# A change to a kernel

A Trainium2 kernel in raw Bass. Each change is traced through the code before it is run; then its result is given, and at the end why.

## The inputs

From the reference program:

~~~python
D_MODEL = 1024
BATCH = 1
SEQ = 1024
DEPTH = 1
MIX_WIDTH = D_MODEL
ATTN_WIDTH = MIX_WIDTH // 2
RET_WIDTH = MIX_WIDTH - ATTN_WIDTH
HEAD_DIM = 64
N_Q_HEADS = ATTN_WIDTH // HEAD_DIM
N_KV_HEADS = 2
GQA_GROUP = N_Q_HEADS // N_KV_HEADS
WINDOW = 128
BLOCK = 128
RET_HEADS = 4
RET_DK = RET_WIDTH // RET_HEADS
RET_DV = RET_WIDTH // RET_HEADS
CHUNK = 128
D_FF = 4 * D_MODEL
EPS = 1e-6
NEG_INF = -1e30
IN_SPLITS = (ATTN_WIDTH, N_KV_HEADS * HEAD_DIM, N_KV_HEADS * HEAD_DIM, RET_HEADS * RET_DK, RET_HEADS * RET_DK, RET_HEADS * RET_DV, RET_WIDTH)
IN_WIDTH = ATTN_WIDTH + 2 * N_KV_HEADS * HEAD_DIM + 2 * RET_HEADS * RET_DK + RET_HEADS * RET_DV + RET_WIDTH
kernel_name = 'hybrid_swa_sink_retention_adaln_block'
_drawn_inputs = setup_inputs
def setup_inputs(seed: int = 0) -> dict:
    key = jax.random.key(seed)
    ks = jax.random.split(key, 14)
    f32 = jnp.float32
    def normal(k, shape, scale):
        return jax.random.normal(k, shape, f32) * scale
    return {
        'x': normal(ks[0], (BATCH, SEQ, D_MODEL), 1.0),
        'c': normal(ks[1], (BATCH, D_MODEL), 1.0),
        'norm1_g': 1.0 + normal(ks[2], (DEPTH, D_MODEL), 0.05),
        'norm2_g': 1.0 + normal(ks[3], (DEPTH, D_MODEL), 0.05),
        'w_ada': normal(ks[4], (DEPTH, D_MODEL, 6 * D_MODEL), 0.5 * D_MODEL ** -0.5),
        'b_ada': normal(ks[5], (DEPTH, 6 * D_MODEL), 0.02),
        'w_in': normal(ks[6], (DEPTH, D_MODEL, IN_WIDTH), D_MODEL ** -0.5),
        'q_norm_g': 1.0 + normal(ks[7], (DEPTH, HEAD_DIM), 0.05),
        'k_norm_g': 1.0 + normal(ks[8], (DEPTH, HEAD_DIM), 0.05),
        'sinks': normal(ks[9], (DEPTH, N_Q_HEADS), 0.5),
        'ret_norm_g': 1.0 + normal(ks[10], (DEPTH, RET_WIDTH), 0.05),
        'w_out': normal(ks[11], (DEPTH, MIX_WIDTH, D_MODEL), MIX_WIDTH ** -0.5),
        'w_mlp1': normal(ks[12], (DEPTH, D_MODEL, D_FF), D_MODEL ** -0.5),
        'w_mlp2': normal(ks[13], (DEPTH, D_FF, D_MODEL), D_FF ** -0.5),
    }
def setup_inputs(seed=0):
    import zlib
    import numpy as np
    out = dict(_drawn_inputs(seed))
    spreads = {}
    factors = {'norm1_g': 3.787,
     'q_norm_g': 8.0,
     'k_norm_g': 8.0,
     'sinks': 200.0,
     'ret_norm_g': 7.364,
     'norm2_g': 8.0}
    for name, (base, spread) in spreads.items():
        noise = np.random.default_rng([zlib.crc32(name.encode()), seed]).standard_normal(out[name].shape)
        drawn = base * np.exp(spread * noise) if base else spread * noise
        out[name] = __import__('jax').numpy.asarray(drawn.astype(out[name].dtype))
    for name, factor in factors.items():
        out[name] = (out[name] * factor).astype(out[name].dtype)
    return out
~~~

## The kernel

This version passes the check below. Parts that the changes do not touch are left out, as marked.

~~~python
from contextlib import ExitStack
import concourse.bass as bass
from concourse import mybir
F32 = mybir.dt.float32
F32R = mybir.dt.float32r
ALU = mybir.AluOpType
ACT = mybir.ActivationFunctionType
AX_X = mybir.AxisListType.X
P = 128
D = 1024
S = 1024
KT = D // P
NB = S // P
HALF = 512
HEAD = 64
NQ, NKV = 8, 2
GQA = NQ // NKV
RH = 4
FF = 4 * D
EPS = 1e-6
IN_W = 2816
TK, TV, TQ, RQ, RK, RG, RV = 0, 1, 2, 6, 10, 14, 18
# ... lines 23 to 36 stand in the diff
C_W = 1552
V_C, V_BADA, V_N1, V_N2, V_RET, V_QG, V_KG, V_ROWS = 0, 8, 56, 64, 72, 76, 77, 78
def shape_constants():
# ... lines 40 to 46 left out
    for h in range(RH):
        lg = np.log1p(-(2.0 ** (-5.0 - h)))
        rel = i[None, :] - i[:, None]
# ... lines 50 to 55 left out
def hybrid_layer(nc, x, c, norm1_g, norm2_g, w_ada, b_ada, w_in, q_norm_g, k_norm_g, sinks,
                 ret_norm_g, w_out, w_mlp1, w_mlp2, consts, x_spill, out):
    ctx = ExitStack()
    with ctx:
        KB = 1024
        BASE = 16512
        ACTS, REG, WTS, TMP = BASE, BASE + 64 * KB, BASE + 160 * KB, BASE + 184 * KB
        def at(name, shape, off, dt=F32):
            return nc.alloc_sbuf_tensor_at(name, [P] + shape, dt, offset=off)
        act_hi = at("act_hi", [KT, S], ACTS, F32R)
        act_lo = at("act_lo", [KT, S], ACTS + 32 * KB, F32R)
# ... lines 67 to 74 stand in the diff
        cst = at("cst", [C_W], TMP)
        small = {}
        o = TMP + C_W * 4
        for name, *shape in (("vec", V_ROWS), ("ct", KT), ("ada", 6 * KT), ("a1", KT), ("a2", KT), ("qg8", 1), ("eps", 1),
# ... lines 79 to 83 left out
        vec, ct, ada, a1, a2, qg8, eps, ss, sd8, rs8, sink, nsink = (
# ... lines 85 to 88 left out
        TMPB = o
# ... lines 90 to 108 left out
        inn0 = at("inn0", [RH, P], ACTS + 62 * KB)
        qd = at("qd", [RH, P], TMPB + 6 * KB)
        st = [at(f"st{i}", [RH, P], TMPB + (8 + 2 * i) * KB) for i in range(2)]
        onr = at("onr", [RH, P], TMPB + 12 * KB)
        rvl = at("rvl", [RH, P], TMPB + 14 * KB)
        wo_hi = at("wo_hi", [N_OUT, HK, P], REG + 32 * KB, F32R)
# ... lines 115 to 128 stand in the diff
        blk2 = cst[:, C_BLK + HEAD - 1:C_BLK + HEAD + 1]
        dist = cst[:, C_DIST:C_DIST + 2 * P]
        HALVES = [slice(0, HALF), slice(HALF, S)]
        def flat(ap):
# ... lines 133 to 140 stand in the diff
            return ctx.enter_context(nc.semaphore(name))
        s_cst, s_vrow, s_sink = sem("consts_loaded"), sem("vectors_loaded"), sem("sinks_loaded")
        s_c, s_id = sem("c_loaded"), sem("identity_loaded")
        s_xin = [sem(f"x_loaded_{n}") for n in range(NB)]
# ... lines 145 to 156 stand in the diff
        s_acc, s_adat, s_adar = sem("ada_partial_done"), sem("ada_turned"), sem("ada_banks_read")
        s_hn, s_v1, s_hi1, s_act1, s_act1p = (sem("x_over_rms"), sem("modulated"), sem("modulated_hi"),
                                              sem("modulated_lo_by_vector"), sem("modulated_lo_by_pool"))
        s_dve = sem("vector_step")
        s_sqb, s_qss, s_sdq, s_riq, s_qn = (sem("qk_squares"), sem("qk_sums"), sem("qk_sd"), sem("qk_rms_inverse"),
                                            sem("qk_normed"))
# ... lines 163 to 170 left out
        s_rt, s_rvn, s_kdn = sem("ret_kv_transposed"), sem("ret_v_natural"), sem("ret_k_natural")
        s_in, s_inn, s_qd = sem("inner_done"), sem("inner_decayed"), sem("q_decayed")
        s_o, s_kv, s_st = sem("ret_out_done"), sem("ret_kv_done"), sem("state_ready")
        s_var, s_rsd, s_nmr, s_on = sem("ret_var"), sem("ret_sd"), sem("ret_norm_terms"), sem("ret_normed")
        s_ot, s_rvl, s_rhi, s_rmix = sem("ret_transposed"), sem("ret_gated"), sem("ret_hi"), sem("ret_split")
# ... lines 176 to 192 stand in the diff
        def n_loads(t):
            return 2 if TQ <= t < TQ + GQA or T_A <= t < T_B else 1
        def loaded(t):
# ... lines 196 to 206 stand in the diff
        ADA_OPS = 2
        ADA_TURN = {KT * (j + 1) // ADA_OPS + 1: j for j in range(4)}
        assert max(ADA_TURN) < RV and NU == N_PROJ - T_ATT
# ... lines 210 to 213 left out
        def _(sp):
# ... lines 215 to 225 left out
            for j in (1, 0):
                sp.dma_start(wada1[KT - 1][:, j * D:(j + 1) * D],
                             w_ada[0, (KT - 1) * P:KT * P, j * D:(j + 1) * D]).then_inc(s_wada1[KT - j], 16)
            w_in_k = w_in[0].rearrange("(k p) n -> p k n", p=P)
            w_in_q = w_in[0][:, 0:NQ * HEAD].rearrange("(k p) (g n) -> p k g n", p=P, g=NKV)
# ... lines 231 to 237 stand in the diff
                wait(sp, s_wlo, t - 1)
                if TQ <= t < TQ + GQA:
                    for g in range(NKV):
                        col = (t - TQ) * HEAD
                        sp.dma_start(w_raw[:, t % 2, :, g * HEAD:(g + 1) * HEAD],
# ... lines 243 to 247 left out
                elif t < T_B:
                    for g in range(NKV):
                        sp.dma_start(w_raw[g * HEAD:(g + 1) * HEAD, t % 2, 0:HK, :],
                                     w_out_q[g][:, :, tokens(t - T_A)]).then_inc(s_raw[t % 2], 16)
                else:
# ... lines 253 to 270 stand in the diff
            pool.dma_start(vrow[V_N1:V_N1 + KT, :], norm1_g.rearrange("l (t p) -> (l t) p", p=P)).then_inc(s_vrow, 16)
# ... lines 272 to 329 left out
            for half in range(2):
                for m in range(KT):
                    u = half * KT + m
                    pool.wait_ge(s_sq2, u + 1)
                    if m:
                        pool.wait_ge(s_sqa, u)
# ... lines 336 to 352 stand in the diff
                        before(k)
# ... lines 354 to 368 stand in the diff
            pe.wait_ge(s_id, 16)
            pe.transpose(ps[:, 6, 0:KT], vrow[V_C:V_C + KT, :], cst[0:KT, C_ID:C_ID + KT]).then_inc(s_vt, 1)
            for n in range(NB + 1):
                if n < NB:
                    pe.wait_ge(s_xin[n], 16)
                    wait(pe, s_xt, n - 1)
                    for k in range(KT):
                        tr = pe.transpose(ps[:, 2 * (n % 2) + k // 4, tokens(k % 4)], xin[:, n % XS, tokens(k)], ident)
                    tr.then_inc(s_xtp, 1)
                if n:
# ... lines 379 to 382 left out
                    for k in range(KT):
                        mm = pe.matmul(ps[:, 4 + 2 * ((n - 1) % 2) + k // 4, tokens(k % 4)],
# ... lines 385 to 389 left out
            def ada_turn(j, bank):
                for m in range(KT):
                    tr = pe.transpose(ps[:, bank + m // 4, tokens(m % 4)],
# ... lines 393 to 415 left out
            def scores(n):
# ... lines 417 to 423 left out
                for p in range(GQA):
                    if p == 2:
                        wait(pe, s_ao, n)
                    for g in range(NKV):
                        rows = slice(g * HEAD, (g + 1) * HEAD)
                        mm = pe.matmul(ps[:, 4 + 2 * g + p // 2, (p % 2) * 256 + lo:(p % 2) * 256 + 256],
# ... lines 430 to 432 left out
            def probs_turn(n):
                pe.wait_ge(s_pn, 2 * n + 2)
                pe.wait_ge(s_adar, 2 + sum(T_ATT + 2 * n + 2 > t for t in ADA_TURN))
                for b in ((0, 1) if n else (1,)):
                    for g in range(NKV):
                        for p in range(GQA):
                            tr = pe.transpose(ps[:, 4 + 2 * b + g, tokens(p)], pr[g][:, p, b * P:(b + 1) * P], ident)
                tr.then_inc(s_pt, 1)
            def attend(n):
                pe.wait_ge(s_pe, n + 1)
                for b in ((0, 1) if n else (1,)):
                    for g in range(NKV):
                        mm = pe.matmul(ps[g * HEAD:(g + 1) * HEAD, 7, :], vnat[:, n - 1 + b, g * HEAD:(g + 1) * HEAD],
                                       prt[:, b, g, :], start=(b == 0 or n == 0), stop=(b == 1))
                mm.then_inc(s_pv, 1)
            pe.wait_ge(s_wlo, 2)
            pe.wait_ge(s_adar, 2)
            def unit_there(un):
                if un % 4 == 3:
# ... lines 452 to 458 stand in the diff
                        unit_there(KT + k)
                    if (t, k) == (1, 7):
                        pe.wait_ge(s_cst, 16)
                        k_sums()
                chain(ps[:, 2 * t + 1, :], t, act_hi, act_lo, HALVES[1], KT, 0, before).then_inc(s_mmp, 1)
            for t in range(2, N_PROJ):
                slot, u = t % 2, t - T_ATT
                pe.wait_ge(s_wlo, t + 1)
                pe.wait_ge(s_evp, t - 1)
                for half in range(2):
                    def before(k):
                        if (half, k) == (0, 4) and TQ < t <= T_ATT:
                            q_sums(t - 1)
                        if (half, k) == (0, 5) and t == TV + 2:
                            turn_v()
                        if (half, k) == (1, 4) and t in ADA_TURN:
                            j = ADA_TURN[t]
                            pe.wait_ge(s_acc, ACC1 + KT * (j + 1))
                            pe.wait_ge(s_vn, 1)
                            wait(pe, s_add, u + 1)
                            ada_turn(j, 6)
                        if (half, k) == (0, 4) and u >= 2 and u % 2 == 0:
                            probs_turn(u // 2 - 1)
                        if (half, k) == (1, 0) and u >= 2 and u % 2 == 0:
                            attend(u // 2 - 1)
                        if (half, k) == (1, 4) and u >= 0 and u % 2 == 0:
                            scores(u // 2)
                        if (t, half, k) == (N_PROJ - 1, 1, 7):
                            probs_turn(NB - 1)
# ... lines 488 to 538 left out
                def before(k):
                    if m == 0:
                        pe.wait_ge(s_amix, half * HK + k + 1)
# ... lines 542 to 565 left out
            for b in range(2 * N_OUT):
# ... lines 567 to 578 left out
                def before(k):
                    if (b, k) == (N_OUT + 1, 1):
                        x1_sums(0)
# ... lines 582 to 594 stand in the diff
                pe.wait_ge(s_act2, u + 1)
# ... lines 596 to 649 stand in the diff
            act.activation(ct[:, :], ps[:, 6, 0:KT], ACT.Silu).then_inc(s_ct, 1)
# ... lines 651 to 790 left out
            for b in range(2 * N_OUT):
# ... lines 792 to 798 left out
                act.activation(sq2[:, b % 2, :], x1t[:, m, HALVES[half]], ACT.Square).then_inc(s_sq2, 1)
                if b == N_OUT + 1:
                    norm2_sd(0)
                for _ in range(NORM2_UNITS.get(b, 0)):
                    norm2_hi()
# ... lines 804 to 851 stand in the diff
            def link(ins):
# ... lines 853 to 855 left out
            def split_lo(t, slot):
                ks = k_tiles(t)
                dve.wait_ge(s_whi, t + 1)
# ... lines 859 to 864 stand in the diff
                                  ALU.subtract).then_inc(s_wlo, 1)
            def split_next(t):
                split_lo(t + 1, (t + 1) % 2)
# ... lines 868 to 1108 left out
            for b in range(2 * N_OUT):
# ... lines 1110 to 1119 left out
                for _ in range(NORM2_UNITS.get(b, 0)):
                    norm2_unit()
            norm2_lo(KT - 1)
# ... lines 1123 to 1176 stand in the diff
    import numpy as np
# ... lines 1178 to 1192 left out
~~~

## The check

Each version is built for the chip and then run in the instruction-level simulator with its race detector on. The run must end, and the outputs must be finite and agree with the reference within bounds. A version can fail by a data race, a semaphore race, a deadlock, NaN or inf, wrong values, a read of memory that it has not written, or a refusal by the build. The simulator fills memory that was never written with NaN and refuses most reads of bytes that still belong to an earlier tile.

## Change 1, to the kernel above

~~~diff
--- before.py
+++ after.py
@@ -23,14 +23,18 @@
 N_PROJ = IN_W // P
 N_OUT = D // P
 XS = 4
-QUARTERS = 4
+CHUNKS = 8
+CF = FF // CHUNKS
+NP = KT // 2
 HK = KT // 2
 T_A = N_PROJ
 T_B = T_A + N_OUT
 T_M = T_B + N_OUT
-N_TILES = T_M + QUARTERS * 2 * KT
 SLOPES = [2.0 ** (-8.0 * (h + 1) / NQ) for h in range(NQ)]
 MASKED = 1e33
+UP_ORDER = (0, 2, 1, 3)
+B11, B21, T2, T1, T3, B22, NT4 = range(7)
+A11, A12, S2, S1, S3, S4, A22 = range(7)
 C_ID, C_BLK, C_DIST, C_DEC, C_QDEC, C_KDEC = 0, 128, 256, 512, 1024, 1536
 C_CHUNK = 1540
 C_SLOPE = 1544
@@ -67,8 +71,9 @@
         hn = at("hn", [KT, S], ACTS + 32 * KB)
         proj = at("proj", [N_PROJ, S], REG + 8 * KB)
         x1t = at("x1t", [KT, S], REG)
-        hid_hi = at("hid_hi", [KT, S], REG + 32 * KB, F32R)
-        hid_lo = at("hid_lo", [KT, S], REG + 64 * KB, F32R)
+        hb_hi = at("hb_hi", [7, 2, HALF], REG + 32 * KB, F32R)
+        hb_lo = at("hb_lo", [7, 2, HALF], REG + 60 * KB, F32R)
+        hb = at("hb", [7, 2, HALF], REG + 60 * KB)
         w_raw = at("w_raw", [2, KT, P], WTS)
         w_hi = at("w_hi", [2, KT, P], WTS + 8 * KB, F32R)
         w_lo = at("w_lo", [2, KT, P], WTS + 16 * KB, F32R)
@@ -115,14 +120,19 @@
         wo_lo = at("wo_lo", [N_OUT, HK, P], REG + 48 * KB, F32R)
         sq2 = at("sq2", [2, HALF], REG + 80 * KB)
         sqa = at("sqa", [2, HALF], REG + 84 * KB)
-        sd2 = at("sd2", [2, HALF], REG + 88 * KB)
-        rinv2 = at("rinv2", [2, HALF], REG + 92 * KB)
+        sd2 = at("sd2", [2, HALF], REG + 68 * KB)
+        rinv2 = at("rinv2", [2, HALF], REG + 72 * KB)
         ht2 = at("ht2", [2, HALF], REG + 64 * KB)
         ones = at("ones", [P], TMPB + 12 * KB)
-        rel = at("rel", [S], TMPB)
-        rsq = at("rsq", [S], TMPB + 4 * KB)
-        fin = at("fin", [S], TMPB + 8 * KB)
-        ost = [at("ost0", [NB, P], TMPB + 12 * KB), at("ost1", [NB, P], TMPB)]
+        rel = at("rel", [S], TMPB + 8 * KB)
+        b12 = at("b12", [HALF], TMPB + 12 * KB)
+        t1f = at("t1f", [HALF], TMPB + 14 * KB)
+        ost = [at(f"ost{m}", [NB, P], ACTS + 4 * m * KB) for m in range(KT)]
+        LO = (REG + 88 * KB, TMPB)
+        wm_hi = [at(f"wm_hi{s}", [14, P], WTS + (8 + 7 * s) * KB, F32R) for s in range(2)]
+        wm_lo = [at(f"wm_lo{s}", [14, P], LO[s], F32R) for s in range(2)]
+        wm_f = [at(f"wm_f{s}", [14, P], LO[s]) for s in range(2)]
+        raw_d = [at(f"raw_d{s}", [4, 2 * P], WTS + 4 * s * KB) for s in range(2)]
         ps = ctx.enter_context(nc.psum_tensor("ps", [P, 8, HALF], F32))
         ident = cst[:, C_ID:C_ID + P]
         blk = cst[:, C_BLK:C_BLK + P]
@@ -133,8 +143,6 @@
             return ap.rearrange("p a b -> p (a b)")
         def bank_pair(slot):
             return flat(ps[:, 2 * slot:2 * slot + 2, :])
-        def tile_of(tensor, m):
-            return flat(tensor[:, bass.ds(m, 1), :])
         def tokens(n):
             return slice(n * P, (n + 1) * P)
         def sem(name):
@@ -145,12 +153,12 @@
         s_wada1 = [sem(f"w_ada1_loaded_{k}") for k in range(KT + 1)]
         s_wada2 = [sem(f"w_ada2_loaded_{i}") for i in range(2)]
         s_raw = [sem("raw_loaded_0"), sem("raw_loaded_1")]
-        s_spill, s_out = sem("x_spilled"), [sem("out_stored_0"), sem("out_stored_1")]
+        s_spill, s_out = sem("x_spilled"), sem("out_stored")
         s_last = sem("last_tile_stored")
         s_back = [sem(f"x_back_{m}") for m in range(KT)]
         s_whi, s_wlo = sem("w_hi_ready"), sem("w_lo_ready")
-        s_mmp, s_mma, s_mmb, s_mmm = (sem(n) for n in ("proj_done", "out_a_done", "out_b_done", "mlp_done"))
-        s_evp, s_eva, s_evb, s_evm = (sem(n) for n in ("proj_stored", "out_a_added", "out_b_added", "mlp_evacuated"))
+        s_mmp, s_mma, s_mmb, s_mmm = (sem(n) for n in ("proj_done", "out_a_done", "out_b_done", "up_tile_done"))
+        s_evp, s_eva, s_evb, s_rel = (sem(n) for n in ("proj_stored", "out_a_added", "out_b_added", "relu_done"))
         s_vt, s_vec, s_ct = sem("vectors_transposed"), sem("vectors_ready"), sem("c_act_ready")
         s_xtp, s_xt, s_ssq, s_sd = sem("x_transposed"), sem("xt_ready"), sem("x_squares"), sem("x_sd")
         s_diag, s_hnp = sem("diag_ready"), sem("x_scaled_transposed")
@@ -176,17 +184,18 @@
         s_sq2, s_sqa, s_ss2, s_sd2 = sem("x1_squares"), sem("x1_squares_summed"), sem("x1_sums"), sem("x1_sd")
         s_ones = sem("ones_set")
         s_h2, s_hi2, s_act2 = sem("normed2"), sem("normed2_hi"), sem("normed2_split")
-        s_rsq, s_hih, s_hid = sem("relu_squared"), sem("hidden_hi"), sem("hidden_ready")
-        s_half, s_ftr, s_ost = sem("last_half_done"), sem("final_transposed"), sem("out_staged")
+        s_sq, s_t2, s_tt = sem("squares_written"), sem("t2_written"), sem("hidden_sums_written")
+        s_hib, s_hit, s_hid = sem("squares_hi"), sem("hidden_sums_hi"), sem("hidden_lo")
+        s_s = sem("weight_sums")
+        s_pd, s_evd = sem("down_product_done"), sem("down_product_added")
+        s_ftr, s_ost = sem("final_transposed"), sem("out_staged")
         out_t = out[0].rearrange("(b p) n -> p b n", p=P)
         block = ctx.enter_context(nc.Block())
         def wait(eng, s, v):
             if not isinstance(v, int) or v > 0:
                 eng.wait_ge(s, v)
-        def wait_used(eng, t, mlp=False):
-            if mlp or (isinstance(t, int) and t >= T_M):
-                eng.wait_ge(s_mmm, t - (T_M - 1))
-            elif t >= T_A:
+        def wait_used(eng, t):
+            if t >= T_A:
                 eng.wait_ge(s_mma, 3 if t == T_A else 2 * min(t - T_A + 1, N_OUT))
             elif t >= 0:
                 eng.wait_ge(s_mmp, t + 1)
@@ -196,11 +205,32 @@
             return 16 * sum(n_loads(v) for v in range(t % 2, t + 1, 2))
         def k_tiles(t):
             return HK if isinstance(t, int) and T_A <= t < T_M else KT
-        def pairs(eng, t0, n, step):
-            assert t0 >= T_M and t0 + 2 * n < N_TILES
-            with eng.Fori(0, n) as i:
-                for s in range(2):
-                    step(i * 2 + (t0 + s), s, i * 16 + loaded(t0 + s + 1))
+        LAST = CHUNKS - 1
+        def unit_used(eng, c, k, last=False):
+            if k <= 0 and not is_first(c):
+                eng.wait_ge(s_pd, c * 28 + 7 * k)
+            elif k <= 3 or (k == 4 and not last):
+                eng.wait_ge(s_mmm, c * 4 + (k + 1))
+            else:
+                eng.wait_ge(s_pd, c * 28 + 7 * (k - (3 if last else 4)))
+        def unit_loaded(eng, c, k):
+            eng.wait_ge(s_raw[k % 2], c * 64 + loaded(T_M + k))
+        def weight(c, k):
+            return c * 8 + (T_M + k + 1)
+        def block_of(tensor, b):
+            return tensor[:, 2 * b:2 * b + 2, :]
+        def chunks(eng, body):
+            body(0)
+            with eng.Fori(1, LAST) as c:
+                body(c)
+            body(LAST)
+        def is_first(c):
+            return isinstance(c, int) and c == 0
+        def is_last(c):
+            return isinstance(c, int) and c == LAST
+        X_BANK, W_BANK, Z_BANK = (4, 7), (5, 2), (6, 3)
+        DOWN = ((X_BANK, True, 0, 0), (W_BANK, True, 0, 0), (X_BANK, False, 0, 1), (Z_BANK, True, 1, 1), (X_BANK, False, 1, 1),
+                (Z_BANK, False, 0, 1), (X_BANK, False, 1, 0))
         ACC1 = KT + 1
         NU = NB * NKV
         T_ATT = TQ + GQA
@@ -231,7 +261,7 @@
             w_out_q = w_out[0][0:NQ * HEAD, :].rearrange("(g k d) n -> g d k n", g=NKV, k=GQA)
             w_out_r = w_out[0][NQ * HEAD:, :].rearrange("(k p) n -> p k n", p=P)
             w1_k = w_mlp1[0].rearrange("(k p) n -> p k n", p=P)
-            w2_k = w_mlp2[0].rearrange("(q k p) n -> p q k n", p=P, q=QUARTERS)
+            w2_k = w_mlp2[0].rearrange("(k p) n -> p k n", p=P)
             def load(slot, src, ks=KT):
                 sp.dma_start(w_raw[:, slot, 0:ks, :], src).then_inc(s_raw[slot], 16)
             for t in range(T_M):
@@ -253,18 +283,29 @@
                     load(t % 2, w_out_r[:, :, tokens(t - T_B)], HK)
                 if t == 1:
                     sp.dma_start(cst[:, C_BLK:], consts[:, C_BLK:]).then_inc(s_cst, 16)
-            for q in range(QUARTERS):
-                for first, src in ((T_M + q * 2 * KT, w1_k[:, :, q * D:(q + 1) * D]),
-                                   (T_M + (q * 2 + 1) * KT, w2_k[:, q, :, :])):
-                    with sp.Fori(0, KT // 2) as i:
-                        for s in range(2):
-                            sp.wait_ge(s_wlo, i * 2 + (first + s - 1))
-                            load(s, src[:, :, bass.ds(i * 2 * P + s * P, P)])
-            for half in range(2):
-                sp.wait_ge(s_ost, KT + half)
+            def load_up(c, k, chunk, f):
+                sp.wait_ge(s_wlo, weight(c, k) - 2)
+                sp.dma_start(w_raw[:, k % 2, :, :],
+                             w1_k[:, :, bass.ds(chunk * CF + f * P, P)]).then_inc(s_raw[k % 2], 16)
+            def load_down(c, k, p):
+                sp.wait_ge(s_wlo, weight(c, k) - 2)
+                sp.dma_start(raw_d[k % 2][:, :, :],
+                             w2_k[:, bass.ds(c * 4, 4), 2 * p * P:2 * (p + 1) * P]).then_inc(s_raw[k % 2], 16)
+            def loads(c):
+                for k in range(1, 4):
+                    load_up(c, k, c, UP_ORDER[k])
+                if not is_last(c):
+                    load_up(c, 4, c + 1, UP_ORDER[0])
+                for p in range(NP):
+                    load_down(c, p + (4 if is_last(c) else 5), p)
+            load_up(0, 0, 0, UP_ORDER[0])
+            chunks(sp, loads)
+            for i in range(4):
+                sp.wait_ge(s_ost, KT - 1 + i)
+                m, half = ((6, 0), (7, 1), (6, 1), (7, 0))[i]
                 blocks = slice(half * NB // 2, (half + 1) * NB // 2)
-                sp.dma_start(out_t[:, blocks, tokens(KT - 1)], ost[1][:, blocks, :]).then_inc(s_last, 16)
-            sp.wait_ge(s_last, 32)
+                sp.dma_start(out_t[:, blocks, tokens(m)], ost[m][:, blocks, :]).then_inc(s_last, 16)
+            sp.wait_ge(s_last, 64)
         @block.gpsimd
         def _(pool):
             pool.dma_start(vrow[V_BADA:V_BADA + 48, :], b_ada.rearrange("l (t p) -> (l t) p", p=P)).then_inc(s_vrow, 16)
@@ -336,17 +377,31 @@
                         pool.tensor_tensor(sqa[:, half, :], sqa[:, half, :], sq2[:, u % 2, :], ALU.add).then_inc(s_sqa, 1)
                     else:
                         pool.tensor_copy(sqa[:, half, :], sq2[:, u % 2, :]).then_inc(s_sqa, 1)
-            for m in range(KT - 1):
+            def weight_sums(c, k, p):
+                slot = k % 2
+                a = [[raw_d[slot][:, 2 * l:2 * l + 2, i * P:(i + 1) * P] for l in range(2)] for i in range(2)]
+                unit_loaded(pool, c, k)
+                unit_used(pool, c, k - 2, is_last(c))
+                pool.tensor_tensor(block_of(wm_f[slot], S1), a[1][0], a[1][1], ALU.add).then_inc(s_s, 1)
+                pool.wait_ge(s_s, c * 12 + (3 * p + 1))
+                pool.tensor_tensor(block_of(wm_f[slot], S2), block_of(wm_f[slot], S1), a[0][0], ALU.subtract).then_inc(s_s, 1)
+                pool.tensor_tensor(block_of(wm_f[slot], S3), a[0][0], a[1][0], ALU.subtract)
+                pool.wait_ge(s_s, c * 12 + (3 * p + 2))
+                pool.tensor_tensor(block_of(wm_f[slot], S4), a[0][1], block_of(wm_f[slot], S2), ALU.subtract).then_inc(s_s, 1)
+            def chunk_sums(c):
+                for p in range(NP):
+                    weight_sums(c, p + (4 if is_last(c) else 5), p)
+            chunks(pool, chunk_sums)
+            for m in range(KT - 2):
                 pool.wait_ge(s_ost, m + 1)
-                pool.dma_start(out_t[:, :, tokens(m)], ost[m % 2][:, :, :]).then_inc(s_out[m % 2], 16)
-            pool.wait_ge(s_out[0], 16 * KT // 2)
-            pool.wait_ge(s_out[1], 16 * (KT // 2 - 1))
+                pool.dma_start(out_t[:, :, tokens(m)], ost[m][:, :, :]).then_inc(s_out, 16)
+            pool.wait_ge(s_out, 16 * (KT - 2))
         @block.tensor
         def _(pe):
-            def passes(bank, wh, wl, hi, lo, first, last):
-                pe.matmul(bank, wh, hi, start=first, stop=False)
-                pe.matmul(bank, wh, lo, start=False, stop=False)
-                return pe.matmul(bank, wl, hi, start=False, stop=last)
+            def passes(bank, wh, wl, hi, lo, first, last, onto=False):
+                pe.matmul(bank, wh, hi, start=first, stop=False, skip_group_check=onto)
+                pe.matmul(bank, wh, lo, start=False, stop=False, skip_group_check=onto)
+                return pe.matmul(bank, wl, hi, start=False, stop=last, skip_group_check=onto)
             def chain(bank, slot, hi, lo, cols, ks, koff=0, before=None, wh=w_hi, wl=w_lo):
                 for k in range(ks):
                     if before is not None:
@@ -354,15 +409,15 @@
                     mm = passes(bank, wh[:, slot, k, :], wl[:, slot, k, :], hi[:, koff + k, cols], lo[:, koff + k, cols],
                                 k == 0, k == ks - 1)
                 return mm
-            def both_tiles(half, part_there, lag=0, done=None):
+            def both_tiles(half, part_there, hi_of, lo_of, lag=0, done=None):
                 for step in range(KT + lag):
                     for s, k in ((0, step), (1, step - lag)):
                         if not 0 <= k < KT:
                             continue
                         if s == 0:
                             part_there(half * KT + k)
-                        mm = passes(ps[:, 2 * s + half, :], w_hi[:, s, k, :], w_lo[:, s, k, :], act_hi[:, k, HALVES[half]],
-                                    act_lo[:, k, HALVES[half]], k == 0, k == KT - 1)
+                        mm = passes(ps[:, 2 * s + half, :], hi_of(s)[:, k, :], lo_of(s)[:, k, :],
+                                    act_hi[:, k, HALVES[half]], act_lo[:, k, HALVES[half]], k == 0, k == KT - 1)
                         if done is not None and k == KT - 1:
                             mm.then_inc(done, 1)
             pe.wait_ge(s_c, 16)
@@ -452,7 +507,7 @@
                     pe.wait_ge(s_act1p, un // 4 + 1)
                 else:
                     pe.wait_ge(s_act1, un - un // 4 + 1)
-            both_tiles(0, unit_there)
+            both_tiles(0, unit_there, lambda s: w_hi[:, s, :, :], lambda s: w_lo[:, s, :, :])
             for t in range(2):
                 def before(k):
                     if t == 0:
@@ -582,13 +637,6 @@
                 chain(ps[:, b % 4, :], m, act_hi, act_lo, HALVES[half], HK, HK, before, wo_hi, wo_lo).then_inc(s_mmb, 1)
                 if b == 2:
                     ret_turn(NB - 1)
-            def product(t, slot, hi, lo, before=None):
-                pe.wait_ge(s_wlo, t + 1)
-                pe.wait_ge(s_evm, t - (T_M + 1))
-                for half in range(2):
-                    mm = chain(ps[:, 2 * slot + half, :], slot, hi, lo, HALVES[half], KT, 0,
-                               (lambda k: before(half, k)) if before else None)
-                mm.then_inc(s_mmm, 1)
             pe.wait_ge(s_wlo, T_M + 2)
             pe.wait_ge(s_evb, 2 * N_OUT - 1)
             def part_there(u):
@@ -596,54 +644,74 @@
                 if u == 2:
                     pe.wait_ge(s_evb, 2 * N_OUT)
                     x1_sums(1)
-            both_tiles(0, part_there)
-            both_tiles(1, part_there, 2, s_mmm)
-            for q in range(QUARTERS):
-                t0 = T_M + q * 2 * KT
-                with pe.Fori(1 if q == 0 else 0, KT // 2) as i:
-                    for s in range(2):
-                        product(i * 2 + (t0 + s), s, act_hi, act_lo)
-                t1 = t0 + KT
-                product(t1, 0, hid_hi, hid_lo, lambda half, k: pe.wait_ge(s_hid, q * KT + k + 1) if half == 0 else None)
-                product(t1 + 1, 1, hid_hi, hid_lo)
-                if q < QUARTERS - 1:
-                    with pe.Fori(1, KT // 2) as i:
-                        for s in range(2):
-                            product(i * 2 + (t1 + s), s, hid_hi, hid_lo)
-            def turn(m, halves=(0, 1), evacuated=0):
-                pe.wait_ge(s_evm, m + (N_TILES - KT - T_M + 1 + evacuated))
-                wait(pe, s_ost, m)
-                for half in halves:
-                    for n in range(NB // 2):
-                        tr = pe.transpose(ps[:, 4 + half, tokens(n)], fin[:, tokens(half * NB // 2 + n)], ident)
+            both_tiles(0, part_there, lambda s: wm_hi[s], lambda s: wm_lo[s])
+            both_tiles(1, part_there, lambda s: wm_hi[s], lambda s: wm_lo[s], 2, s_mmm)
+            def up_tile(c, k):
+                slot = k % 2
+                pe.wait_ge(s_wlo, weight(c, k))
+                pe.wait_ge(s_rel, c * 4 + (k - 1))
+                if k == 1:
+                    pe.wait_ge(s_evd, c * 28 - 1)
+                for half in range(2):
+                    for t in range(KT):
+                        mm = passes(ps[:, 2 * slot + half, :], wm_hi[slot][:, t, :], wm_lo[slot][:, t, :],
+                                    act_hi[:, t, HALVES[half]], act_lo[:, t, HALVES[half]], t == 0, t == KT - 1)
+                mm.then_inc(s_mmm, 1)
+            def turn(m, half, bank):
+                for n in range(NB // 2):
+                    tr = pe.transpose(ps[:, bank, tokens(n)], x1t[:, m, tokens(half * NB // 2 + n)], ident)
                 tr.then_inc(s_ftr, 1)
-            turn(0)
-            with pe.Fori(1, KT // 2 - 1) as i:
-                for s in range(2):
-                    product(i * 2 + (t1 + s), s, hid_hi, hid_lo)
-                    turn(i * 2 + (s - 1))
-            product(N_TILES - 2, 0, hid_hi, hid_lo)
-            turn(KT - 3)
-            pe.wait_ge(s_wlo, N_TILES)
-            pe.wait_ge(s_evm, N_TILES - T_M - 2)
-            chain(ps[:, 2, :], 1, hid_hi, hid_lo, HALVES[0], KT).then_inc(s_half, 1)
-            def before(k):
-                if k == 0:
-                    turn(KT - 2)
-                if k == 5:
-                    turn(KT - 1, (0,))
-            chain(ps[:, 3, :], 1, hid_hi, hid_lo, HALVES[1], KT, 0, before).then_inc(s_half, 1)
-            turn(KT - 1, (1,), 1)
+            def down_pair(c, k, p):
+                slot = k % 2
+                e = 7 * p
+                def added(n):
+                    pe.wait_ge(s_evd, c * 28 + n)
+                pe.wait_ge(s_wlo, weight(c, k))
+                if p >= 2 or not is_first(c):
+                    added(e - 7)
+                for i, (banks, first, _, _) in enumerate(DOWN):
+                    if p == 0 and i == A12:
+                        pe.wait_ge(s_hid, c * 8 + 7)
+                    if p == 0 and i == S2:
+                        pe.wait_ge(s_hid, c * 8 + 8)
+                    if i in (S2, S3, S4, A22):
+                        added(e + {S2: 1, S3: 3, S4: 4, A22: 5}[i])
+                    if is_last(c):
+                        if p and i in (S2, S4):
+                            m = 2 * (p - 1) + (i == S4)
+                            added(e - (i == S2))
+                            wait(pe, s_ost, m)
+                            turn(m, 0, 0)
+                            turn(m, 1, 1)
+                        if p == NP - 1 and i == A22:
+                            pe.wait_ge(s_ost, KT - 2)
+                            turn(KT - 2, 0, 0)
+                            turn(KT - 1, 1, 5)
+                    for j in range(2):
+                        mm = passes(ps[:, banks[p % 2], :], block_of(wm_hi[slot], i)[:, j, :], block_of(wm_lo[slot], i)[:, j, :],
+                                    hb_hi[:, i, j, :], hb_lo[:, i, j, :], first and j == 0, j == 1, not first)
+                    mm.then_inc(s_pd, 1)
+            def mlp(c):
+                for k in range(2 if is_first(c) else 1, 4 if is_last(c) else 5):
+                    up_tile(c, k)
+                for p in range(NP):
+                    down_pair(c, p + (4 if is_last(c) else 5), p)
+            chunks(pe, mlp)
+            pe.wait_ge(s_evd, CHUNKS * 28 - 1)
+            turn(KT - 2, 1, 1)
+            pe.wait_ge(s_evd, CHUNKS * 28)
+            turn(KT - 1, 0, 4)
         @block.scalar
         def _(act):
-            def split_hi(t, slot, count, mlp=False):
+            def split_hi(t, slot, count):
                 ks = k_tiles(t)
                 act.wait_ge(s_raw[slot], count)
                 if isinstance(t, int) and T_B <= t < T_M:
                     act.activation(wo_hi[:, t - T_B, :, :], w_raw[:, slot, 0:ks, :], ACT.Copy).then_inc(s_whi, 1)
                     return
-                wait_used(act, t - 2, mlp)
-                act.activation(w_hi[:, slot, 0:ks, :], w_raw[:, slot, 0:ks, :], ACT.Copy).then_inc(s_whi, 1)
+                wait_used(act, t - 2)
+                act.activation(wm_hi[slot][:, 0:ks, :] if t >= T_M else w_hi[:, slot, 0:ks, :], w_raw[:, slot, 0:ks, :],
+                               ACT.Copy).then_inc(s_whi, 1)
             def split_next(t):
                 split_hi(t + 1, (t + 1) % 2, loaded(t + 1))
             act.wait_ge(s_vt, 1)
@@ -804,48 +872,78 @@
             norm2_sd(1)
             for _ in range(KT):
                 norm2_hi()
-            def up(q):
-                t0 = T_M + q * 2 * KT
-                def step(t, slot, count):
-                    split_hi(t + 1, 1 - slot, count, mlp=True)
-                    relu_split(t, slot, t - t0, q)
-                return step
-            def relu_split(t, slot, m, q):
-                act.wait_ge(s_mmm, t - (T_M - 1))
-                wait(act, s_rsq, m + q * KT)
-                act.activation(rel[:, :], bank_pair(slot), ACT.Relu).then_inc(s_evm, 1)
-                act.wait_ge(s_rsq, m + (q * KT + 1))
-                act.activation(tile_of(hid_hi, m), rsq[:, :], ACT.Copy).then_inc(s_hih, 1)
-            def down(t, slot, count):
-                split_hi(t + 1, 1 - slot, count, mlp=True)
-            for q in range(QUARTERS):
-                t0 = T_M + q * 2 * KT
-                if q == 0:
-                    split_hi(t0 + 2, 0, loaded(t0 + 2), mlp=True)
-                    relu_split(t0, 0, 0, 0)
-                    relu_split(t0 + 1, 1, 1, 0)
-                    pairs(act, t0 + 2, KT // 2 - 1, up(0))
-                else:
-                    pairs(act, t0, KT // 2, up(q))
-                if q < QUARTERS - 1:
-                    pairs(act, t0 + KT, KT // 2, down)
-            def stage(m, slot):
-                act.wait_ge(s_ftr, m + 1)
-                if not isinstance(m, int) or m >= 2:
-                    act.wait_ge(s_out[slot], (m - slot) * 8)
-                act.activation(flat(ost[slot][:, :, :]), flat(ps[:, 4:6, :]), ACT.Copy).then_inc(s_ost, 1)
-            t1 = N_TILES - KT
-            for m in range(KT - 1):
-                down(t1 + m, m % 2, loaded(t1 + m + 1))
-                if m:
-                    stage(m - 1, (m - 1) % 2)
-            stage(KT - 2, 0)
-            for half in range(2):
-                act.wait_ge(s_ftr, KT + half)
-                if half == 0:
-                    act.wait_ge(s_out[1], 16 * (KT // 2 - 1))
-                act.activation(flat(ost[1][:, half * NB // 2:(half + 1) * NB // 2, :]), ps[:, 4 + half, :],
+            def up_hi(c, k):
+                unit_loaded(act, c, k)
+                unit_used(act, c, k - 2)
+                act.activation(wm_hi[k % 2][:, 0:KT, :], w_raw[:, k % 2, :, :], ACT.Copy).then_inc(s_whi, 1)
+            def down_hi(c, k):
+                slot = k % 2
+                unit_loaded(act, c, k)
+                unit_used(act, c, k - 2, is_last(c))
+                act.activation(wm_hi[slot][:, 0:4, :], raw_d[slot][:, :, 0:P], ACT.Copy)
+                act.activation(block_of(wm_hi[slot], A22), raw_d[slot][:, 2:4, P:], ACT.Copy)
+            def sums_hi(c, k, p):
+                slot = k % 2
+                act.wait_ge(s_s, c * 12 + 3 * (p + 1))
+                act.activation(wm_hi[slot][:, 4:12, :], wm_f[slot][:, 4:12, :], ACT.Copy).then_inc(s_whi, 1)
+            def relu(c, a):
+                u = c * 4 + a
+                act.wait_ge(s_mmm, u + 1)
+                wait(act, s_sq, u)
+                act.activation(rel[:, :], bank_pair(a % 2), ACT.Relu).then_inc(s_rel, 1)
+            def first_hi(c, a):
+                u, j = c * 4 + a, a // 2
+                act.wait_ge(s_sq, u + 1)
+                act.activation(hb_hi[:, B11, j, :], hb[:, B11, j, :], ACT.Copy).then_inc(s_hib, 1)
+                act.wait_ge(s_tt, u + 1)
+                act.activation(hb_hi[:, T1, j, :], t1f[:, :], ACT.Copy).then_inc(s_hit, 1)
+            def second_hi(c, a):
+                act.wait_ge(s_sq, c * 4 + (a + 1))
+                act.activation(hb_hi[:, B21:B22 + 1:B22 - B21, a // 2, :], hb[:, B21:B22 + 1:B22 - B21, a // 2, :],
+                               ACT.Copy).then_inc(s_hib, 1)
+            def second_sums_hi(c, a):
+                act.wait_ge(s_tt, c * 4 + (a + 1))
+                act.activation(hb_hi[:, T2:NT4 + 1:2, a // 2, :], hb[:, T2:NT4 + 1:2, a // 2, :], ACT.Copy).then_inc(s_hit, 1)
+            def stage(m, half, bank):
+                act.activation(flat(ost[m][:, half * NB // 2:(half + 1) * NB // 2, :]), ps[:, bank, :],
                                ACT.Copy).then_inc(s_ost, 1)
+            def mlp(c):
+                last = is_last(c)
+                if is_first(c):
+                    up_hi(c, 2)
+                    relu(c, 0)
+                first_hi(c, 0)
+                if not is_first(c):
+                    up_hi(c, 2)
+                relu(c, 1)
+                second_hi(c, 1)
+                second_sums_hi(c, 1)
+                up_hi(c, 3)
+                relu(c, 2)
+                first_hi(c, 2)
+                if not last:
+                    up_hi(c, 4)
+                relu(c, 3)
+                d0 = 4 if last else 5
+                down_hi(c, d0)
+                second_hi(c, 3)
+                sums_hi(c, d0, 0)
+                second_sums_hi(c, 3)
+                if not last:
+                    relu(c, 4)
+                for p in range(1, NP):
+                    down_hi(c, d0 + p)
+                    sums_hi(c, d0 + p, p)
+                    if last:
+                        for m in (2 * p - 2, 2 * p - 1):
+                            act.wait_ge(s_ftr, 2 * m + 2)
+                            act.activation(flat(ost[m][:, :, :]), flat(ps[:, 0:2, :]), ACT.Copy).then_inc(s_ost, 1)
+                if not last:
+                    up_hi(c, 9)
+            chunks(act, mlp)
+            for i, (m, half, bank) in enumerate(((6, 0, 0), (7, 1, 5), (6, 1, 1), (7, 0, 4))):
+                act.wait_ge(s_ftr, 2 * (KT - 2) + i + 1)
+                stage(m, half, bank)
         @block.vector
         def _(dve):
             own = [0]
@@ -859,6 +957,10 @@
                 if isinstance(t, int) and T_B <= t < T_M:
                     m = t - T_B
                     dve.tensor_tensor(wo_lo[:, m, :, :], w_raw[:, slot, 0:ks, :], wo_hi[:, m, :, :].bitcast(F32),
+                                      ALU.subtract).then_inc(s_wlo, 1)
+                    return
+                if t >= T_M:
+                    dve.tensor_tensor(wm_lo[slot][:, 0:ks, :], w_raw[:, slot, 0:ks, :], wm_hi[slot][:, 0:ks, :].bitcast(F32),
                                       ALU.subtract).then_inc(s_wlo, 1)
                     return
                 dve.tensor_tensor(w_lo[:, slot, 0:ks, :], w_raw[:, slot, 0:ks, :], w_hi[:, slot, 0:ks, :].bitcast(F32),
@@ -1123,54 +1225,111 @@
             for _ in range(KT):
                 norm2_unit()
             norm2_lo(2 * KT - 1)
-            def square_split(t, m, q):
-                dve.wait_ge(s_evm, t - (T_M - 1))
-                wait(dve, s_hid, m + q * KT)
-                dve.tensor_tensor(rsq[:, :], rel[:, :], rel[:, :], ALU.mult).then_inc(s_rsq, 1)
-                dve.wait_ge(s_hih, m + (q * KT + 1))
-                dve.tensor_tensor(tile_of(hid_lo, m), rsq[:, :], tile_of(hid_hi, m).bitcast(F32),
+            def up_lo(c, k):
+                slot = k % 2
+                dve.wait_ge(s_whi, weight(c, k))
+                for part in range(2):
+                    ts = slice(part * HK, (part + 1) * HK)
+                    lo = dve.tensor_tensor(wm_lo[slot][:, ts, :], w_raw[:, slot, ts, :], wm_hi[slot][:, ts, :].bitcast(F32),
+                                           ALU.subtract)
+                    if part == 0:
+                        yield
+                lo.then_inc(s_wlo, 1)
+                yield
+            def down_lo(c, k):
+                slot = k % 2
+                dve.wait_ge(s_whi, weight(c, k))
+                dve.tensor_tensor(wm_lo[slot][:, 0:4, :], raw_d[slot][:, :, 0:P], wm_hi[slot][:, 0:4, :].bitcast(F32), ALU.subtract)
+                yield
+                dve.tensor_tensor(wm_lo[slot][:, 4:8, :], wm_f[slot][:, 4:8, :], wm_hi[slot][:, 4:8, :].bitcast(F32), ALU.subtract)
+                yield
+                dve.tensor_tensor(wm_lo[slot][:, 8:12, :], wm_f[slot][:, 8:12, :], wm_hi[slot][:, 8:12, :].bitcast(F32),
+                                  ALU.subtract)
+                dve.tensor_tensor(block_of(wm_lo[slot], A22), raw_d[slot][:, 2:4, P:], block_of(wm_hi[slot], A22).bitcast(F32),
+                                  ALU.subtract).then_inc(s_wlo, 1)
+                yield
+            def at_once(parts):
+                for _ in parts:
+                    pass
+            def first_squares(c, a):
+                u, j = c * 4 + a, a // 2
+                dve.wait_ge(s_rel, u + 1)
+                if a == 0 and not is_first(c):
+                    dve.wait_ge(s_pd, c * 28)
+                if not (is_first(c) and a == 0):
+                    dve.wait_ge(s_hid, c * 8 + 2 * a)
+                dve.tensor_tensor(hb[:, B11, j, :], rel[:, HALVES[0]], rel[:, HALVES[0]], ALU.mult)
+                dve.tensor_tensor(b12[:, :], rel[:, HALVES[1]], rel[:, HALVES[1]], ALU.mult).then_inc(s_sq, 1)
+                dve.wait_ge(s_sq, u + 1)
+                dve.tensor_tensor(t1f[:, :], b12[:, :], hb[:, B11, j, :], ALU.subtract).then_inc(s_tt, 1)
+            def first_lo(c, a):
+                u, j = c * 4 + a, a // 2
+                dve.wait_ge(s_tt, u + 1)
+                dve.wait_ge(s_hib, u + 1)
+                dve.tensor_tensor(hb_lo[:, B11, j, :], hb[:, B11, j, :], hb_hi[:, B11, j, :].bitcast(F32),
                                   ALU.subtract).then_inc(s_hid, 1)
-            def up(q):
-                t0 = T_M + q * 2 * KT
-                def step(t, slot, count):
-                    split_lo(t + 1, 1 - slot)
-                    square_split(t, t - t0, q)
-                return step
-            def down(q):
-                t1 = T_M + (q * 2 + 1) * KT
-                def step(t, slot, count):
-                    if not isinstance(t, int) or t + 1 < N_TILES:
-                        split_lo(t + 1, 1 - slot)
-                    m = t - t1
-                    dve.wait_ge(s_mmm, t - (T_M - 1))
-                    if q == QUARTERS - 1:
-                        wait(dve, s_ftr, m)
-                    dve.scalar_tensor_tensor(out=tile_of(x1t, m) if q < QUARTERS - 1 else fin[:, :], in0=bank_pair(slot),
-                                             scalar=ada[:, bass.ds(m + 5 * KT, 1)], in1=tile_of(x1t, m),
-                                             op0=ALU.mult, op1=ALU.add).then_inc(s_evm, 1)
-                return step
-            for q in range(QUARTERS):
-                t0 = T_M + q * 2 * KT
-                if q == 0:
-                    split_lo(t0 + 2, 0)
-                    square_split(t0, 0, 0)
-                    square_split(t0 + 1, 1, 0)
-                    pairs(dve, t0 + 2, KT // 2 - 1, up(0))
-                else:
-                    pairs(dve, t0, KT // 2, up(q))
-                if q < QUARTERS - 1:
-                    pairs(dve, t0 + KT, KT // 2, down(q))
-            t1 = N_TILES - KT
-            for s in range(2):
-                down(QUARTERS - 1)(t1 + s, s, 0)
-            pairs(dve, t1 + 2, KT // 2 - 2, down(QUARTERS - 1))
-            down(QUARTERS - 1)(N_TILES - 2, 0, 0)
-            dve.wait_ge(s_ftr, KT - 1)
-            for half in range(2):
-                dve.wait_ge(s_half, half + 1)
-                dve.scalar_tensor_tensor(out=fin[:, HALVES[half]], in0=ps[:, 2 + half, :],
-                                         scalar=ada[:, 6 * KT - 1:6 * KT], in1=x1t[:, KT - 1, HALVES[half]],
-                                         op0=ALU.mult, op1=ALU.add).then_inc(s_evm, 1)
+                dve.wait_ge(s_hit, u + 1)
+                dve.tensor_tensor(hb_lo[:, T1, j, :], t1f[:, :], hb_hi[:, T1, j, :].bitcast(F32),
+                                  ALU.subtract).then_inc(s_hid, 1)
+            def second_squares(c, a):
+                u, j = c * 4 + a, a // 2
+                dve.wait_ge(s_rel, u + 1)
+                dve.tensor_tensor(hb[:, B21:B22 + 1:B22 - B21, j, :], rel[:, :].rearrange("p (h n) -> p h n", h=2),
+                                  rel[:, :].rearrange("p (h n) -> p h n", h=2), ALU.mult).then_inc(s_sq, 1)
+                dve.wait_ge(s_sq, u + 1)
+                dve.tensor_tensor(hb[:, T2, j, :], hb[:, B22, j, :], t1f[:, :], ALU.subtract).then_inc(s_t2, 1)
+                dve.tensor_tensor(hb[:, T3, j, :], hb[:, B22, j, :], b12[:, :], ALU.subtract)
+                dve.wait_ge(s_t2, c * 2 + (j + 1))
+                dve.tensor_tensor(hb[:, NT4, j, :], hb[:, B21, j, :], hb[:, T2, j, :], ALU.subtract).then_inc(s_tt, 1)
+            def second_lo(c, a):
+                u, j = c * 4 + a, a // 2
+                dve.wait_ge(s_tt, u + 1)
+                dve.wait_ge(s_hib, u + 1)
+                dve.tensor_tensor(hb_lo[:, B21:B22 + 1:B22 - B21, j, :], hb[:, B21:B22 + 1:B22 - B21, j, :],
+                                  hb_hi[:, B21:B22 + 1:B22 - B21, j, :].bitcast(F32), ALU.subtract).then_inc(s_hid, 1)
+            def second_sums_lo(c, a):
+                dve.wait_ge(s_hit, c * 4 + (a + 1))
+                dve.tensor_tensor(hb_lo[:, T2:NT4 + 1:2, a // 2, :], hb[:, T2:NT4 + 1:2, a // 2, :],
+                                  hb_hi[:, T2:NT4 + 1:2, a // 2, :].bitcast(F32), ALU.subtract).then_inc(s_hid, 1)
+            def add_products(c, p, parts):
+                for i, (banks, _, o, half) in enumerate(DOWN):
+                    m, e = 2 * p + o, 7 * p + i
+                    dve.wait_ge(s_pd, c * 28 + (e + 1))
+                    if not (is_first(c) and e == 0):
+                        dve.wait_ge(s_evd, c * 28 + e)
+                    dve.scalar_tensor_tensor(out=x1t[:, m, HALVES[half]], in0=ps[:, banks[p % 2], :],
+                                             scalar=ada[:, 5 * KT + m:5 * KT + m + 1], in1=x1t[:, m, HALVES[half]],
+                                             op0=ALU.mult, op1=ALU.add).then_inc(s_evd, 1)
+                    if i in (0, 2, 4):
+                        next(parts, None)
+                at_once(parts)
+            def mlp(c):
+                last = is_last(c)
+                if is_first(c):
+                    at_once(up_lo(c, 2))
+                first_squares(c, 0)
+                first_lo(c, 0)
+                if not is_first(c):
+                    at_once(up_lo(c, 2))
+                second_squares(c, 1)
+                second_lo(c, 1)
+                second_sums_lo(c, 1)
+                at_once(up_lo(c, 3))
+                first_squares(c, 2)
+                first_lo(c, 2)
+                if not last:
+                    at_once(up_lo(c, 4))
+                second_squares(c, 3)
+                second_lo(c, 3)
+                d0 = 4 if last else 5
+                at_once(down_lo(c, d0))
+                second_sums_lo(c, 3)
+                for p in range(NP):
+                    if p < NP - 1:
+                        add_products(c, p, down_lo(c, d0 + p + 1))
+                    else:
+                        add_products(c, p, iter(()) if last else up_lo(c, 9))
+            chunks(dve, mlp)
 _INS = ["x", "c", "norm1_g", "norm2_g", "w_ada", "b_ada", "w_in", "q_norm_g", "k_norm_g", "sinks", "ret_norm_g",
         "w_out", "w_mlp1", "w_mlp2"]
 def kernel(**inputs):
~~~

### Trace

**Step 1. Hunks in order.**
- Constants: `CHUNKS=8`, `CF=512`, `NP=4`, `UP_ORDER`, and indices for seven B and seven A blocks.
- SBUF: `hb_hi` at REG+32K, `hb`/`hb_lo` at REG+60K. `sd2`/`rinv2` move to REG+68K/72K. `wm_hi`, `wm_lo`/`wm_f`, `raw_d`, `b12`, `t1f` and eight `ost` over `act_hi` are new.
- Semaphores: `s_rel`, `s_sq`, `s_t2`, `s_tt`, `s_hib`, `s_hit`, `s_hid`, `s_s`, `s_pd`, `s_evd`; one `s_out`.
- Helpers: `unit_used`, `unit_loaded`, `weight`, `chunks`, `DOWN` with banks X (4,7), W (5,2), Z (6,3).
- SP: 512-wide MLP chunks, last four half-tile stores. Pool: weight sums, six stores.
- PE: `up_tile`, `turn` from `x1t`, `down_pair`.
- ACT: hi parts, relu, staging. DVE: lo parts, squares, sums, `add_products`.

**Step 2. Does the seven-product algebra hold?** Pool forms S1=A21+A22, S2=S1-A11, S3=A11-A21, S4=A12-S2. DVE forms T1=B12-B11, T2=B22-T1, T3=B22-B12, NT4=B21-T2. X accumulates A11·B11, +S2·T2, +S3·T3, +A22·NT4. Z accumulates S1·T1, +S4·B22. By `DOWN`, C11 receives X then W; C12 receives X after S2 plus final Z; C22 receives the first Z plus X after S3; C21 receives final X. All four are right. `UP_ORDER` puts f=0,2,1,3 in B1/B2 with j=0,0,1,1, matching `raw_d` rows 0:2 and 2:4. The slice `B21:B22+1:4` gives 1,5 and `T2:NT4+1:2` gives 2,4,6.

**Step 3. Do the regions fit?** `hb_hi` covers REG+32..60K and `hb_lo` 60..88K. `wm_lo[0]` covers 88..95K inside a 96K region. `wm_hi` covers WTS+8..15K and 15..22K inside 24K. `wm_lo[1]` covers TMPB..+7K, then `rel` 8..12K, `b12` 12..14K, `t1f` 14..16K. `ones` shares `b12`'s start, but `relu` waits `s_mmm`, signalled after `x1_sums(1)` on PE. The first `wm_lo` writes fall in unprinted parts (calls of `split_next`), so their order against retention data under TMPB and REG+88K stays unseen.

**Step 4. May `wm_hi[1]` overwrite old weights?** Its first 4K lies on WTS+15..19K, over `w_lo[0]`. `split_hi(T_M+1)` calls `wait_used(act, T_M-1)`, which waits `s_mma` for 16, every out-A chain. PE has finished reading there.

**Step 5. Weight units.** `weight(c,k)=c*8+T_M+k+1`; units 1..4 are up and 5..8 down, and k=9 is unit 1 of the next chunk. In the last chunk the downs are 4..7. `unit_used(c,0)` for c=3 waits `s_pd` 84, three chunks of 28. k=4 waits `s_mmm` 4c+5; k=5 waits 28c+7. With `last`, k=4 waits 28c+7. SP's wait `weight-2` is the previous user's lo, and that lo follows `sums_hi`, which waits `s_s` 3(p+1), so Pool has read `raw_d`. S3 has no increment but precedes S4 on Pool, and each Q7 core takes its share in program order.

**Step 6. Hidden buffers.** `s_hid` gains 2 for a=0, 2 for a=1, 2 for a=2, 2 for a=3: eight per chunk. `first_squares(c,2)` waits 8c+4, so `t1f` and `b12` are free. `relu` waits `s_sq` u before rewriting `rel`. `second_lo` works in place only after `s_tt` u+1, when NT4 has read B21, and after `s_hib` u+1. `hb` at the next chunk waits `s_pd` 28c. S2 on PE waits `s_hid` 8c+8, covering T2 and later operands; A12 waits 8c+7, covering B21.

**Step 7. Banks.** `up_tile(c,1)` writes banks 2,3 after `s_rel` 4c and `s_evd` 28c-1; the one remaining product is in bank 7. `up_tile(c,2)` waits `s_rel` 4c+1, the reader of banks 0,1. X is rewritten only after `added(e+1)`, `(e+4)`, `(e+5)` for S2, S4, A22 and `(e+3)` for S3; Z at S4 needs e+4, the read of Z after S1. These agree with the add order.

**Step 8. Can a middle chunk stall?** Take c=3, p=1. DVE adds product 0, then `next(parts)` waits `s_whi` for unit 7. ACT does `down_hi(7)` after `s_pd` 84+7 and `sums_hi(7)` after Pool. ACT has nothing between `sums_hi(6)` and that, since `if last:` is false. The chunk moves on.

**Step 9. Does the same hold in chunk 7, where staging is inserted?** Here d0=4.
- ACT at p=1: `down_hi(c,5)`, `sums_hi(c,5,1)`, then for m in (0,1) `act.wait_ge(s_ftr, 2*m+2)`, i.e. 2 and then 4. Only afterwards, at p=2, come `down_hi(c,6)` and `sums_hi(c,6,2)`, the increment taking `s_whi` to `weight(7,6)`.
- PE at p=1, e=7: `turn(0,...)` at i=S2=2 after `added(8)` and `added(6)`; `s_ftr` becomes 2. `turn(1,...)` comes at i=S4=5, behind `added(e+3)` at S3 (10) and `added(e+4)` at S4 (11).
- DVE: `add_products(c,1,down_lo(c,6))`. At i=0 it adds and brings `s_evd` to 28c+8. As i is in (0,2,4) it runs `next(parts,None)`, whose first line is `dve.wait_ge(s_whi, weight(c,6))`.

**Step 10. Is the circle closed?** DVE stands on `s_whi` for unit 6 with `s_evd` at 28c+8. ACT has signalled only through unit 5 (`down_hi` gives no increment, `sums_hi` one) and stands on `s_ftr` 4. PE passes S2 and S1 (no `added` in S1) and stands at S3 on `s_evd` 28c+10. Only DVE increments `s_evd`, only PE increments `s_ftr`, and only ACT increments `s_whi`. Could PE issue `turn(1)` earlier? No: its queue is in program order and the S3 wait comes first. Could unit 6's hi be issued before staging? The loop body places staging after `sums_hi(c,d0+p,p)` and before the next `down_hi`. No schedule avoids the three-way wait.

**Step 11. Anything met earlier?** Counts through chunk 6 hold. The output stores use distinct `ost[m]`; Pool sends m=0..5 and SP the four halves after `s_ost` 7..10. They would only matter past the stall. The unseen `split_next` placement remains a smaller possibility of a race.

**Step 12. Forecast.** The certain fault is the last chunk's cycle: DVE on `s_whi`, ACT on `s_ftr`, PE on `s_evd`. The version is expected to hang in the last chunk, in down pair p=1, unless an unprinted placement gives a race sooner.

Verdict before the run: it deadlocks (chance of passing: 3 in 100).

### Result

The version deadlocked.

~~~text
DeadlockException: Deadlock detected!
simulate(): machine quiescent with 23 timeline(s) still parked — deadlock:
  core 0 I-377: parked on SemWait { wait: SyncWait { sync_type: semaphore, id: 223, ant_name: Some("out_staged"), wait_mode: sem_ge_imm, wait_value: Some(7), wait_reg: None }, receive_overhead_ns: 0 }
  core 0 I-4302: parked on SemWait { wait: SyncWait { sync_type: semaphore, id: 221, ant_name: Some("down_product_added"), wait_mode: sem_ge_imm, wait_value: Some(206), wait_reg: None }, receive_overhead_ns: 29 }
  core 0 I-5363: parked on SemWait { wait: SyncWait { sync_type: semaphore, id: 222, ant_name: Some("final_transposed"), wait_mode: sem_ge_imm, wait_value: Some(4), wait_reg: None }, receive_overhead_ns: 8 }
  core 0 I-700: parked on SemWait { wait: SyncWait { sync_type: semaphore, id: 220, ant_name: Some("down_product_done"), wait_mode: sem_ge_imm, wait_value: Some(210), wait_reg: None }, receive_overhead_ns: 35 }
[cut]
~~~

## Trying a fix

Step 10's cycle is the fault: I-4302's `down_product_added` 206 is 28·7+10, PE at S3, and I-5363's `final_transposed` 4 is ACT staging m=1. DVE's `s_whi` wait is likely in the cut part. Staging must follow the next pair's `sums_hi`.

~~~diff
--- before.py
+++ after.py
@@ -936,5 +936,5 @@
                     sums_hi(c, d0 + p, p)
                     if last:
-                        for m in (2 * p - 2, 2 * p - 1):
+                        for m in range(max(0, 2 * p - 4), 2 * p if p == NP - 1 else 2 * p - 2):
                             act.wait_ge(s_ftr, 2 * m + 2)
                             act.activation(flat(ost[m][:, :, :]), flat(ps[:, 0:2, :]), ACT.Copy).then_inc(s_ost, 1)
~~~

ACT now issues units 5 and 6, stages m=0,1, issues unit 7, then stages m=2..5. Unit 6 needs only pair 0; unit 7 needs pair 1, whose second turn needs `s_ost` 1, already given. So DVE always gets its `s_whi` before PE needs the later sums. `s_ost` still ends at 10. The remaining risk is a race or wrong value in the tail, which the hang kept from running; the printed waits there agree. Chance of passing: 86 in 100.

The patched version passed the check.

The run confirms that the moved staging removes the stall and that the tail which the hang had hidden passes the check; the patched version was not run on a chip. The patch cures the fault. It gives up staging m=0,1 ahead of unit 6's hi and m=2,3 ahead of unit 7's. The "must" in the try is too strong: by the code, untried, another place is `add_products`: in the last chunk, start `next(parts, None)` only at i=4, when the adds that `turn(1, ...)` needs are done.

## Why change 1 failed

The deciding rule comes from the code: each engine's stream meets its waits in program order, and each count in the cycle is raised by one engine. Before the change the loop called `down(t1 + m, ...)`, which split tile m+1's hi, and then `stage(m - 1, ...)`, so each staging wait came after the hi of tile m+1, and the turn that it waited for needed no hi later than tile m's. A chip would hang too, since the waits are real semaphores.

The trace in hindsight. The forecast was right, by the true cause. Steps 9 and 10 decided it.

Step 7 is false in "X is rewritten only after `added(e+1)`, `(e+4)`, `(e+5)` for S2, S4, A22": `DOWN` gives S4 the `Z_BANK`, so X is rewritten at S2, S3 and A22, after e+1, e+3 and e+5.

Step 4 is false in "over `w_lo[0]`" as the whole of WTS+15..19K: 15..16K is the end of `w_hi` slot 1.

Step 3 rested on left-out `split_next` calls. The patched version keeps that layout, and no race was reported in the simulator.

To carry over. When a wait is put into one engine's stream, check that whatever raises its count does not need, directly or through other engines, a count that the same engine raises only after that wait.
